# A change to a kernel

A Trainium2 kernel in raw Bass. Each change is traced through the code before it is run; then its result is given, and at the end why.

## The inputs

From the reference program:

~~~python
D_MODEL = 1024
BATCH = 1
SEQ = 256
DEPTH = 2
PLE_DIM = 256
D_FF = 2816
D_RNN = D_MODEL
RNN_BLOCKS = 16
RNN_BW = D_RNN // RNN_BLOCKS
CONV_W = 4
RG_C = 8.0
N_HEADS = 8
HEAD_DIM = 128
D_ATTN = N_HEADS * HEAD_DIM
Q_BLOCK = 128
N_IN = 2 * D_RNN + 3 * D_ATTN + N_HEADS + 2 * D_MODEL
EPS = 1e-6
GRID_W = 64
CTX_LEN = 256
CONV_WIDTH = 31
CONV_PAD = (CONV_WIDTH - 1) // 2
N_Q_HEADS = 16
N_KV_HEADS = 4
HEAD_DIM_2 = 64
WINDOW = 128
BLOCK = 128
ROPE_BASE = 10000.0
NORM_EPS = 1e-6
N_MOD = 9
N_CONV_LAYERS = (DEPTH + 1) // 2
N_ATTN_LAYERS = DEPTH // 2
Q_DIM = N_Q_HEADS * HEAD_DIM_2
KV_DIM = N_KV_HEADS * HEAD_DIM_2
_drawn_inputs = setup_inputs
def setup_inputs(seed=0):
    out = dict(first_inputs(seed))
    for name, value in second_inputs(seed + 1).items():
        if name != "x":
            out[name + "_2"] = value
    return out
def setup_inputs(seed=0):
    import zlib
    import numpy as np
    out = dict(_drawn_inputs(seed))
    spreads = {}
    factors = {'merge_b': 8.0,
     'rg_ba': 24.613,
     'rg_bx': 8.0,
     'q_norm': 5.802,
     'k_norm': 6.455,
     'ple_norm': 4.62,
     'ple_b_gate': 8.0,
     'conv_pw1_b_2': 8.0,
     'conv_dw_b_2': 5.441,
     'conv_ln_g_2': 2.688,
     'conv_ln_b_2': 7.131,
     'conv_pw2_b_2': 4.57,
     'attn_sink_2': 8.0}
    for name, (base, spread) in spreads.items():
        noise = np.random.default_rng([zlib.crc32(name.encode()), seed]).standard_normal(out[name].shape)
        drawn = base * np.exp(spread * noise) if base else spread * noise
        out[name] = __import__('jax').numpy.asarray(drawn.astype(out[name].dtype))
    for name, factor in factors.items():
        out[name] = (out[name] * factor).astype(out[name].dtype)
    return out
~~~

## The kernel

This version passes the check below. Parts that the changes do not touch are left out, as marked.

~~~python
import numpy as np
import concourse.bass as bass
from concourse import mybir
F32 = mybir.dt.float32
F32R = mybir.dt.float32r
ALU = mybir.AluOpType
ACT = mybir.ActivationFunctionType
AX_X = mybir.AxisListType.X
P = 128
T = 256
D = 1024
C = D // P
DEPTH = 2
# ... lines 14 to 16 left out
HEADS = 8
PLE = 256
RNN_BW = 64
N_MOD = 9
QH, KVH, HD = 16, 4, 64
# ... lines 22 to 24 left out
NEG = -3.0e38
# ... lines 26 to 36 stand in the diff
K2_Q, K2_KV, K2_WO, K2_FFN4 = K2_L1 + FFN_B, K2_L1 + FFN_B + 4, K2_L1 + FFN_B + 6, K2_L1 + FFN_B + 10
K2_END = K2_FFN4 + FFN_B
class Unit:
    def __init__(self, q, k):
        self.q, self.k = q, k
        self.slot = k % 4
        self.par = k % 2
    def later(self, by):
        return Unit(self.q, self.k + by)
    def last(self):
        return isinstance(self.q, int) and 4 * self.q + self.k >= 4 * Q_SECOND + K2_END
    def raw_full(self):
        return (self.q + (self.k // 4 + 1)) * 32
    def raw_free(self):
        return self.q * 8 + (2 * self.k + 2)
    def split_free(self, t):
        return self.q * 8 + (2 * self.k + t + 1)
    def hi_done(self, t):
        return self.q * 8 + (2 * self.k + t + 1)
    def lo_done(self, t):
        return self.q * 8 + (2 * self.k + t + 9)
    def mm_done(self, t):
        return self.q * 8 + (2 * self.k + t + 5)
    def banks_free(self):
# ... lines 61 to 69 stand in the diff
    0, 8, 16, 32, 64, 72, 80, 88, 96, 104, 112, 120, 121)
R_LAYER = 122
R_FINAL, R_NORM, R_PW1B, R_DWB, R_LNG, R_LNB, R_PW2B, R_FING, R_C, R_CCTX = (
    0, 8, 56, 72, 80, 88, 96, 104, 112, 120)
# ... lines 74 to 80 stand in the diff
    i = np.arange(P)
# ... lines 82 to 87 stand in the diff
    inv = (np.float32(10000.0) ** (-np.arange(n_freq, dtype=np.float32) / np.float32(n_freq))).astype(np.float32)
# ... lines 89 to 102 left out
def build(nc, A, out):
# ... lines 104 to 112 left out
    with ctx:
        Xx = sb("Xx", [P, C, T])
        Xc = sb("Xc", [P, C, T])
# ... lines 116 to 125 left out
        raw = sb("raw", [P, 4, C, 256])
        wh = sb("wh", [P, 2, C, 256], F32R)
        wl = sb("wl", [P, 2, C, 256], F32R)
# ... lines 129 to 132 left out
        Tt = sb("Tt", [P, 2, 512])
        Pp = sb("Pp", [P, 2, 512])
        Ss = sb("Ss", [P, 512])
        Rr = sb("Rr", [P, 512])
        par = sb("par", [P, PAR_TILES, P])
        cur = sb("cur", [P, R_LAYER])
        half = sb("half", [P, R_LAYER])
        co = sb("co", [P, CO_N])
# ... lines 141 to 144 left out
        ones = sb("ones", [P, P])
        MOD = sb("MOD", [P, DEPTH, N_MOD * C, 2])
        cs = sb("cs", [P, C, 4], F32R)
        tiny = sb("tiny", [P, 64])
        S1 = sb("S1", [P, 3, C, 2])
        G1 = sb("G1", [P, 3, C, 2])
        eps = sb("eps", [P, 2])
# ... lines 152 to 170 left out
        ps = ctx.enter_context(nc.psum_tensor("ps", [P, 8, 512], F32))
        def sem(name):
            return ctx.enter_context(nc.semaphore(name))
        raw_full = [sem(f"raw_full{i}") for i in range(4)]
        hi_done, lo_done, mm_done = sem("hi_done"), sem("lo_done"), sem("mm_done")
        banks_free = [sem(f"banks_free{i}") for i in range(2)]
# ... lines 177 to 180 left out
        sq_done, ss_done, std_done, hp_done, hh_done, h_done = (
            sem(n) for n in ("sq_done", "ss_done", "std_done", "hp_done", "hh_done", "h_done"))
# ... lines 183 to 190 left out
        y_done, yh_done, ya_done = sem("y_done"), sem("yh_done"), sem("ya_done")
        rm_done, bc_done, qkn_done, s_done, nmax_done, exp_done, pn_done, tr_done, pt_done, pv_done, oh_done, \
            o_done = (sem(n) for n in ("rm_done", "bc_done", "qkn_done", "s_done", "nmax_done", "exp_done",
                                       "pn_done", "tr_done", "pt_done", "pv_done", "oh_done", "o_done"))
# ... lines 195 to 201 stand in the diff
        rot_mm, rot_done, dup_mm, dup_done, sink_mm, sink_done = (
            sem(n) for n in ("rot_mm", "rot_done", "dup_mm", "dup_done", "sink_mm", "sink_done"))
        s2_done, nm2_done, e2_done, pn2_done, tr2_done, pt2_done, pv2_done, oh2_done, o2_done = (
            sem(n) for n in ("s2_done", "nm2_done", "e2_done", "pn2_done", "tr2_done", "pt2_done", "pv2_done",
                             "oh2_done", "o2_done"))
        out_mm, out_copied, stored = sem("out_mm"), sem("out_copied"), sem("stored")
        def bank(u, t, n=512):
            return ps[:, 2 * u.par + t, 0:n]
        def pair(u):
# ... lines 211 to 216 stand in the diff
            yield 2, [(kind, i, Unit(q, k + 2 * len(order) + j)) for j, (kind, i) in enumerate(last)]
        def ada_index(s, g, i):
            return g * GROUP_ADA + (s * (ADA_UNITS // 2) + i)
# ... lines 220 to 332 left out
        def _(pe):
            pe.sem_inc(mm_done, 4)
            pe.sem_inc(rg_mm, 1)
            pe.sem_inc(f_mm, 1)
# ... lines 337 to 342 stand in the diff
                        pe.wait_ge(banks_free[u.par], u.banks_free())
# ... lines 344 to 354 stand in the diff
                    return lambda kc: buf[:, s, kc, :]
# ... lines 356 to 381 stand in the diff
                            done = fi * FC + g * 8
                            def ready(kc, done=done):
                                pe.wait_ge(f_done, done + (kc + 1))
# ... lines 385 to 390 stand in the diff
            for i, n in enumerate(PAR_ROWS):
                mm = nc.tensor.transpose(ps[:, i // 4, (i % 4) * P:(i % 4) * P + n], prow[0:n, i, :],
                                         ident[0:n, 0:n])
            mm.then_inc(turned, 1)
            nc.tensor.matmul(ps[:, 7, 0:QH], ones[0:1, :], tiny[0:1, 48:64], start=True, stop=True) \
                .then_inc(sink_mm, 1)
            def turn_tokens(src, bank0):
                for b in range(4):
                    for i in range(4):
                        mm = nc.tensor.transpose(ps[:, bank0 + b, i * P:(i + 1) * P],
                                                 src[:, i % 2, (2 * b + i // 2) * P:(2 * b + i // 2 + 1) * P], ident)
                    mm.then_inc(turned, 1)
# ... lines 403 to 414 stand in the diff
                for kc in range(C):
                    nc.tensor.matmul(ps[0:HEADS, 4, 0:T], wf[:, kc, :], Hh[:, 0, kc, :].bitcast(F32),
                                     start=(kc == 0), stop=False)
                    mm = nc.tensor.matmul(ps[0:HEADS, 4, 0:T], wf[:, kc, :], Hl[:, 0, kc, :].bitcast(F32),
# ... lines 419 to 500 left out
                for j in range(4):
# ... lines 502 to 508 left out
                    linear(u.later(1), part(Fh, T, 1), part(Fl, T, 1), T, ready=o_ready if j == 0 else None)
                def m_ready(kc):
# ... lines 511 to 539 stand in the diff
            for kc in range(C):
# ... lines 541 to 543 left out
                mm = nc.tensor.matmul(ps[:, 5, 0:T], ones[:], conv_c[:, kc, :], start=(kc == 0), stop=(kc == C - 1),
# ... lines 545 to 550 left out
            def z_ready(kc):
# ... lines 552 to 562 stand in the diff
                pe.wait_ge(banks_free[ue.par], ue.read_out())
# ... lines 564 to 607 left out
            for h in range(QH):
# ... lines 609 to 621 left out
                for kb in range(4):
                    o = ps[HD * (h % 2):HD * (h % 2) + HD, 6 + (h // 2) % 2, 0:T]
                    mm = nc.tensor.matmul(o, v2[:, kb, HD * (h // 4):HD * (h // 4) + HD],
                                          two(Tt[:, kb // 2, :])[:, kb % 2, :], start=(kb == 0), stop=(kb == 3))
                mm.then_inc(pv2_done, 1)
            def o2_ready(kc):
# ... lines 628 to 636 stand in the diff
                        kc = 4 * b + i
                        pe.wait_ge(final_done, kc + 1)
                        mm = nc.tensor.transpose(ps[:, 4 + 2 * n + b, i * P:(i + 1) * P],
                                                 Xx[:, kc, n * P:(n + 1) * P], ident)
# ... lines 641 to 674 stand in the diff
                    for s in range(n // T):
                        src = Pp[:, kc % 2, s * T:(s + 1) * T]
                        if shift is None:
                            ins = nc.scalar.activation(Hh[:, s, kc, :], src, ACT.Copy)
# ... lines 679 to 693 stand in the diff
                            src = Pp[:, u.par, 0:n] if n == T else two(Pp[:, u.par, :])
                            nc.scalar.activation(dst, src, ACT.Copy).then_inc(fh_done, 1)
            act.wait_ge(eps_there, 1)
            act.wait_ge(par_there, 1)
            nc.scalar.activation(tiny[:, 0:16], tiny[:, 16:32], ACT.Exp, scale=-1.0).then_inc(lam_exp, 1)
            nc.scalar.activation(tiny[:, 32:48], par[:, 2, R_C:R_C + 16], ACT.Tanh, scale=0.5).then_inc(c_tanh, 1)
# ... lines 700 to 716 stand in the diff
                    u = Unit(q, k + 4 + j)
                    hi(u.later(2), 0)
                    act.wait_ge(mm_done, u.mm_done(1))
                    nc.scalar.activation(two(Tt[:, u.par, :]), pair(u), ACT.Square).then_inc(gelu_sq, 1)
# ... lines 721 to 792 left out
                for j in range(4):
# ... lines 794 to 801 left out
                    for t in range(2):
                        r = R_MERGE + C + 2 * j + t
                        ins = nc.scalar.activation(Tt[:, j % 2, t * T:(t + 1) * T], bank(u, t, T), ACT.Tanh, scale=0.5,
# ... lines 805 to 808 left out
                    hi(u.later(2), 1)
                    act.wait_ge(mp_done, l * 4 + (j + 1))
# ... lines 811 to 842 stand in the diff
                act.wait_ge(mm_done, u.mm_done(1))
# ... lines 844 to 855 left out
            for kc in range(C):
# ... lines 857 to 861 left out
                nc.scalar.activation(Tt[:, kc % 2, T:512], Kb[:, kc, :], ACT.Tanh, scale=tiny[:, kc:kc + 1],
# ... lines 863 to 876 stand in the diff
                act.wait_ge(dup_mm, kv + 1)
                nc.scalar.activation(kdup[:, kv, :], ps[:, 6 + kv % 2, :], ACT.Copy).then_inc(dup_done, 1)
# ... lines 879 to 881 left out
            for h in range(QH):
# ... lines 883 to 891 left out
                for i in range(2):
                    if h >= 1:
                        act.wait_ge(pv2_done, h)
                    nc.scalar.activation(Tt[:, i, :], ps[:, 4 + i, :], ACT.Copy).then_inc(pt2_done, 1)
# ... lines 896 to 906 stand in the diff
                    nc.scalar.activation(otok[:, n, 512 * b:512 * (b + 1)], ps[:, 4 + 2 * n + b, :], ACT.Copy) \
                        .then_inc(out_copied, 1)
        @block.vector
        def _(dve):
            dve.sem_inc(lo_done, 8)
            dve.sem_inc(banks_free[0], 1)
            dve.sem_inc(banks_free[1], 1)
# ... lines 914 to 926 stand in the diff
            def rms(norm_i, n):
# ... lines 928 to 934 stand in the diff
                        x = (Xx, Xc)[s]
                        ins = stt(Pp[:, kc % 2, s * T:(s + 1) * T], x[:, kc, :], gain(kc, s), Rr[:, s * T:(s + 1) * T],
                                  ALU.mult, ALU.mult)
                    ins.then_inc(hp_done, 1)
                product(0)
                product(1)
                for kc in range(C):
                    dve.wait_ge(hh_done, hn * C + (kc + 1))
                    for s in range(n // T):
                        p, h = Pp[:, kc % 2, s * T:(s + 1) * T], Hh[:, s, kc, :].bitcast(F32)
                        if shift is None:
                            ins = V.tensor_tensor(Hl[:, s, kc, :], p, h, ALU.subtract)
                        else:
                            ins = stt(Hl[:, s, kc, :], p, shift(kc, s), h, ALU.add, ALU.subtract)
                    ins.then_inc(h_done, 1)
# ... lines 950 to 973 stand in the diff
                            dve.drain()
                            dve.wait_ge(mm_done, u.mm_done(1))
                            V.tensor_tensor(Pp[:, u.par, 0:n], Ss[:, 0:n], bank(u, 1, n), ALU.mult) \
                                .then_inc(banks_free[u.par], 1)
                        elif gate is None:
                            dve.wait_ge(mm_done, u.mm_done(1))
                            x = Xx[:, 2 * i:2 * i + 2, :]
                            stt(x, pair(u), 0.25, x, ALU.mult, ALU.add).then_inc(banks_free[u.par], 1)
# ... lines 982 to 988 stand in the diff
                                o, p, h = Fl[:, 0, i, :], Pp[:, u.par, 0:n], Fh[:, 0, i, :]
                            else:
                                o, p, h = Fl[:, 0:2, i, :], two(Pp[:, u.par, :]), Fh[:, 0:2, i, :]
                            V.tensor_tensor(o, p, h.bitcast(F32), ALU.subtract).then_inc(f_done, 1)
# ... lines 993 to 1040 left out
            V.tensor_tensor(cs[:, :, 2:4], Ss[:, 0:16].rearrange("p (s c) -> p c s", s=2), cs[:, :, 0:2].bitcast(F32),
                            ALU.subtract).then_inc(c_there, 1)
            V.tensor_copy(tiny[:, 16:32], ps[:, 7, 0:QH])
            for b in range(4):
# ... lines 1045 to 1053 stand in the diff
                q = l * Q_LAYER
                V.tensor_copy(cur[:], par[:, bass.ds(l, 1), 0:R_LAYER].rearrange("p l f -> p (l f)"))
# ... lines 1056 to 1065 stand in the diff
                    dve.wait_ge(mm_done, u.mm_done(1))
                    for s in range(4):
                        for t in range(2):
                            kc = 2 * j + t
                            tap = cur[:, R_CONV + 8 * (3 - s) + kc:R_CONV + 8 * (3 - s) + kc + 1]
                            if s == 0:
                                ins = V.tensor_scalar(Xc[:, kc, :], bank(u, t, T), tap,
# ... lines 1073 to 1210 left out
                for j in range(4):
                    u = Unit(q, k + 36 + j)
                    lo(u.later(2), 0)
# ... lines 1214 to 1226 stand in the diff
                    ue, u = u, u.later(1)
                    lo(u.later(2), 0)
                    dve.wait_ge(banks_free[ue.par], ue.read_out())
                    dve.wait_ge(mm_done, u.mm_done(1))
                    stt(two(Ss[:]), two(Tt[:, j % 2, :]), 1.0, pair(u), ALU.add, ALU.mult)
# ... lines 1232 to 1238 stand in the diff
                stt(Xx[:, kc, :], Xx[:, kc, :], par[:, 2, R_FINAL + kc:R_FINAL + kc + 1], Rr[:, 0:T], ALU.mult, ALU.mult)
# ... lines 1240 to 1255 left out
            def gain(i):
                return lambda kc, s: S1[:, i, kc, s:s + 1]
            def gate(i):
                return lambda kc, s: G1[:, i, kc, s:s + 1]
            def shift(l, i):
                return lambda kc, s: MOD[:, l, (3 * i) * C + kc, s:s + 1]
# ... lines 1262 to 1264 left out
            V.tensor_scalar(par[:, 3, :], par[:, 3, :], 0.5, None, ALU.mult)
# ... lines 1266 to 1274 stand in the diff
                lo(u.later(2), 0)
# ... lines 1276 to 1333 left out
            for j in range(4):
                u = Unit(q, K2_PW2 + j)
# ... lines 1336 to 1349 stand in the diff
                dve.drain()
# ... lines 1351 to 1407 left out
            for j in range(4):
                u = Unit(q, K2_WO + j)
# ... lines 1410 to 1417 stand in the diff
                stt(Xx[:, kc, :], Xx[:, kc, :], par[:, 2, R_FING + kc:R_FING + kc + 1], Rr[:, 0:T], ALU.mult, ALU.mult) \
# ... lines 1419 to 1436 left out
~~~

## The check

Each version is built for the chip and then run in the instruction-level simulator with its race detector on. The run must end, and the outputs must be finite and agree with the reference within bounds. A version can fail by a data race, a semaphore race, a deadlock, NaN or inf, wrong values, a read of memory that it has not written, or a refusal by the build. The simulator fills memory that was never written with NaN and refuses most reads of bytes that still belong to an earlier tile. The race detector takes semaphore waits and drains, with what follows from them, as order. Queue order serves between TensorE's matmuls and transposes, except in the row-tile case below; on another engine it does not order a compute instruction's write after an earlier compute instruction's read, whatever the distance. It also counts as data races, when nothing orders them, two engines on one PSUM bank and 32-partition quadrant, reads included; two matmuls from different row tiles of one tiling mode into one bank and quadrant; and two Pool instructions in which different Q7 cores both read or both write the same 16 partitions, the cores being counted from each operand's start partition. A wait on an engine's compute instruction covers its earlier compute instructions. Most reads of SBUF or PSUM bytes last written under another tensor's name are refused, padding included.

## Change 1, to the kernel above

~~~diff
--- before.py
+++ after.py
@@ -26,11 +26,11 @@
 GELU_C = 0.7978845608028654
 GELU_A = 0.044715
 ADA_UNITS = N_MOD * D // 256
-GROUP_ADA = 4
+GROUP_ADA = 8
 FFN_A = 52
 FFN_B = 34
 K_MIX, K_FFN2, K_PLE, K_LAYER = FFN_A, FFN_A + 40, 2 * FFN_A + 40, 2 * FFN_A + 48
-assert ADA_UNITS == 2 * (2 * GROUP_ADA + 10) and K_LAYER % 4 == 0
+assert ADA_UNITS == 2 * (2 * GROUP_ADA + 2) and K_LAYER % 4 == 0
 Q_LAYER = K_LAYER // 4
 Q_SECOND = DEPTH * Q_LAYER
 K2_CONV, K2_PW2, K2_FFN2, K2_L1 = FFN_B, FFN_B + 8, FFN_B + 12, 2 * FFN_B + 12
@@ -61,9 +61,9 @@
         return self.q * 2 + (self.k // 2 + 1)
     def read_out(self):
         return self.q * 2 + (self.k // 2 + 2)
-FULL_GROUP = [("G", 0), ("G", 1), ("A", 0), ("G", 2), ("G", 3), ("A", 1), ("G", 4), ("G", 5), ("A", 2),
-              ("G", 6), ("G", 7), ("A", 3), ("O", 0), ("O", 1), ("O", 2), ("O", 3)]
-LAST_GROUP = [x for i in range(10) for x in ((("G", i) if i < 6 else ("O", i - 6)), ("A", i))]
+FULL_GROUP = [("G", 0)] + [x for i in range(1, 8) for x in (("G", i), ("A", i - 1))] \
+    + [("O", 0), ("A", 7), ("O", 1), ("O", 2), ("O", 3)]
+LAST_GROUP = [("G", 0), ("G", 1), ("A", 0)] + [("G", i) for i in range(2, 6)] + [("O", i) for i in range(4)] + [("A", 1)]
 PLAIN_FULL = [x for x in FULL_GROUP if x[0] != "A"]
 PLAIN_LAST = [x for x in LAST_GROUP if x[0] != "A"]
 R_FFN1, R_MIX, R_MERGE, R_CONV, R_CONVB, R_BA, R_BX, R_LAM, R_FFN2, R_PLE, R_PLEB, R_QN, R_KN = (
@@ -74,7 +74,7 @@
 PAR_TILES = 7
 PAR_ROWS = (R_LAYER, R_LAYER, 128, 128, (TAPS - 16) * 8, 72, 72)
 PAR_LOADS = 2 * 13 + 10 + 2 + 2
-CO_IDENT, CO_LOW, CO_UP, CO_PICK, CO_N = 0, 128, 256, 384, 384 + 32
+CO_IDENT, CO_LOW, CO_UP, CO_PICK, CO_SUM, CO_N = 0, 128, 256, 384, 416, 418
 RO_COS, RO_SIN, RO_ROT, RO_DUP, RO_N = 0, 256, 512, 640, 896
 def shape_constants():
     co = np.zeros((P, CO_N), np.float32)
@@ -82,6 +82,8 @@
     co[:, CO_IDENT:CO_IDENT + P] = np.eye(P)
     co[:, CO_LOW:CO_LOW + P] = np.where(i[None, :] <= i[:, None], 0.0, NEG)
     co[:, CO_UP:CO_UP + P] = np.where(i[None, :] >= i[:, None], 0.0, NEG)
+    for r in range(4):
+        co[r, CO_SUM + r % 2] = 1.0
     co[:, CO_PICK + 15] = 1.0
     ro = np.zeros((P, RO_N), np.float32)
     n_freq = HD // 4
@@ -195,7 +197,7 @@
         gb_tanh, mp_done, mh_done, m_done = sem("gb_tanh"), sem("mp_done"), sem("mh_done"), sem("m_done")
         p_in, p_turned, pth_done, p_there, pg_tanh = (
             sem(n) for n in ("p_in", "p_turned", "pth_done", "p_there", "pg_tanh"))
-        mod_there, ro_in = sem("mod_there"), sem("ro_in")
+        mod_turned, mod_there, ro_in = sem("mod_turned"), sem("mod_there"), sem("ro_in")
         cv_tanh, cv_done, mu_mm, cen_done, csq_done, var_mm, cstd_done, z_done, zt_done, zp_done, zh_done, z_there = (
             sem(n) for n in ("cv_tanh", "cv_done", "mu_mm", "cen_done", "csq_done", "var_mm", "cstd_done",
                              "z_done", "zt_done", "zp_done", "zh_done", "z_there"))
@@ -211,6 +213,8 @@
             return ps[:, 2 * u.par:2 * u.par + 2, 0:T]
         def two(ap):
             return ap.rearrange("p (s n) -> p s n", s=2)
+        def tile_of(w, t, mod):
+            return w[:, 4 * t:4 * t + 4, :] if mod else w[:, :, P * t:P * t + P]
         def groups_of(eng, q, k, order, last):
             with eng.Fori(0, 2) as g:
                 yield g, [(kind, i, Unit(q + g * (len(order) // 4), k + j)) for j, (kind, i) in enumerate(order)]
@@ -337,6 +341,22 @@
             def out_of(u, t, n):
                 return bank(u, t, n) if n == T else two(bank(u, t))
             def linear(u, xh, xl, n, kc_n=C, ready=None, tiles=(0, 1)):
+                def products(kc, t):
+                    w = slice(P * t, P * t + P)
+                    o = out_of(u, t, n)
+                    nc.tensor.matmul(o, wh[:, u.par, kc, w], xh(kc), start=(kc == 0), stop=False)
+                    nc.tensor.matmul(o, wh[:, u.par, kc, w], xl(kc), start=False, stop=False)
+                    return nc.tensor.matmul(o, wl[:, u.par, kc, w], xh(kc), start=False, stop=(kc == kc_n - 1))
+                if ready is not None and len(tiles) == 2:
+                    pe.wait_ge(lo_done, u.lo_done(1))
+                    pe.wait_ge(banks_free[u.par], u.banks_free())
+                    for kc in range(kc_n):
+                        ready(kc)
+                        for t in tiles:
+                            mm = products(kc, t)
+                            if kc == kc_n - 1:
+                                mm.then_inc(mm_done, 1)
+                    return
                 for t in tiles:
                     pe.wait_ge(lo_done, u.lo_done(t))
                     if t == 0:
@@ -344,11 +364,7 @@
                     for kc in range(kc_n):
                         if ready is not None and t == 0:
                             ready(kc)
-                        w = slice(P * t, P * t + P)
-                        o = out_of(u, t, n)
-                        nc.tensor.matmul(o, wh[:, u.par, kc, w], xh(kc), start=(kc == 0), stop=False)
-                        nc.tensor.matmul(o, wh[:, u.par, kc, w], xl(kc), start=False, stop=False)
-                        mm = nc.tensor.matmul(o, wl[:, u.par, kc, w], xh(kc), start=False, stop=(kc == kc_n - 1))
+                        mm = products(kc, t)
                     mm.then_inc(mm_done, 1)
             def part(buf, n, s=0):
                 if n == T:
@@ -356,26 +372,34 @@
                 return lambda kc: buf[:, 0:2, kc, :]
             def h_ready(norm):
                 return lambda kc: pe.wait_ge(h_done, norm * C + (kc + 1))
-            def norm_sums(norm, n):
-                for kc in range(C):
-                    pe.wait_ge(sq_done, norm * C + (kc + 1))
-                    nc.tensor.matmul(ps[:, 4, 0:n], ones[:], Tt[:, kc % 2, 0:n], start=(kc == 0),
-                                     stop=(kc == C - 1)).then_inc(ss_done, 1)
+            def sums(norm, i, n):
+                pe.wait_ge(sq_done, norm * 4 + (i + 1))
+                for t in range(2):
+                    o = ps[:, 4, 0:T] if n == T else two(ps[:, 4, :])
+                    sq = Tt[:, i % 2, t * T:(t + 1) * T] if n == T else Tt[:, :, t * T:(t + 1) * T]
+                    mm = nc.tensor.matmul(o, ones[:], sq, start=(i == 0 and t == 0), stop=(i == 3 and t == 1))
+                mm.then_inc(ss_done, 1)
             def modulation(u):
+                o = ps[0:4, 2 * u.par, 0:256]
                 for t in range(2):
                     pe.wait_ge(lo_done, u.lo_done(t))
                     if t == 0:
                         pe.wait_ge(banks_free[u.par], u.banks_free())
-                    for kc in range(C):
-                        w = slice(P * t, P * t + P)
-                        nc.tensor.matmul(bank(u, t, 4), wh[:, u.par, kc, w], cs[:, kc, :], start=(kc == 0), stop=False)
-                        mm = nc.tensor.matmul(bank(u, t, 4), wl[:, u.par, kc, w], cs[:, kc, :], start=False,
-                                              stop=(kc == C - 1))
+                    for kc in range(4 * t, 4 * t + 4):
+                        nc.tensor.matmul(o, cs[:, kc, :], wh[:, u.par, kc, :], start=(kc == 0), stop=False)
+                        mm = nc.tensor.matmul(o, cs[:, kc, :], wl[:, u.par, kc, :], start=False, stop=(kc == C - 1))
                     mm.then_inc(mm_done, 1)
-            def ffn(q, k, fi, hn, n, order, last):
+            def turn_modulation(u):
+                pe.wait_ge(banks_free[u.par], u.read_out())
+                for t in range(2):
+                    a = 4 * u.par + 2 * t
+                    mm = nc.tensor.matmul(ps[:, 5, a:a + 2], Pp[0:4, u.par, T + P * t:T + P * (t + 1)],
+                                          co[0:4, CO_SUM:CO_SUM + 2], start=True, stop=True)
+                mm.then_inc(mod_turned, 1)
+            def ffn(q, k, fi, hn, n, order, last, after):
                 for g, units in groups_of(pe, q, k, order, last):
                     held = 8 if not isinstance(g, int) else GROUPS[2]
-                    for kind, i, u in units:
+                    for j, (kind, i, u) in enumerate(units):
                         if kind == "G":
                             linear(u, part(Hh, n), part(Hl, n), n, ready=h_ready(hn) if i == 0 else None)
                         elif kind == "O":
@@ -385,6 +409,14 @@
                             linear(u, part(Fh, n), part(Fl, n), n, held, ready if i == 0 else None)
                         else:
                             modulation(u)
+                        if j >= 1 and units[j - 1][0] == "A":
+                            turn_modulation(units[j - 1][2])
+                        if isinstance(g, int) and j >= 1 and units[j - 1][0] == "O":
+                            sums(after, units[j - 1][1], n)
+                if units[-1][0] == "A":
+                    turn_modulation(units[-1][2])
+                else:
+                    sums(after, 3, n)
             pe.wait_ge(small_in, 48)
             pe.wait_ge(ones_there, 1)
             pe.wait_ge(par_in, 16 * PAR_LOADS)
@@ -403,12 +435,12 @@
             pe.wait_ge(tok_in, 16)
             turn_tokens(xtok, 2)
             pe.wait_ge(c_there, 1)
+            for i in range(4):
+                sums(0, i, T)
             with pe.Fori(0, DEPTH) as l:
                 q = l * Q_LAYER
-                norm_sums(l * 4, T)
-                ffn(q, 0, l * 2, l * 4, T, FULL_GROUP, LAST_GROUP)
+                ffn(q, 0, l * 2, l * 4, T, FULL_GROUP, LAST_GROUP, l * 4 + 1)
                 k = K_MIX
-                norm_sums(l * 4 + 1, T)
                 for j in range(8):
                     linear(Unit(q, k + j), part(Hh, T), part(Hl, T), T, ready=h_ready(l * 4 + 1) if j == 0 else None)
                 pe.wait_ge(wf_in, l * 16 + 16)
@@ -511,29 +543,32 @@
                     pe.wait_ge(m_done, l * 4 + (kc // 2 + 1))
                 for j in range(4):
                     linear(Unit(q, k + 36 + j), part(Hh, T, 1), part(Hl, T, 1), T, ready=m_ready if j == 0 else None)
-                norm_sums(l * 4 + 2, T)
-                ffn(q, K_FFN2, l * 2 + 1, l * 4 + 2, T, FULL_GROUP, LAST_GROUP)
+                    if j >= 1:
+                        sums(l * 4 + 2, j - 1, T)
+                sums(l * 4 + 2, 3, T)
+                ffn(q, K_FFN2, l * 2 + 1, l * 4 + 2, T, FULL_GROUP, LAST_GROUP, l * 4 + 3)
                 pe.wait_ge(p_in, l * 16 + 16)
                 for i in range(4):
                     mm = nc.tensor.transpose(ps[:, 7, i * P:(i + 1) * P], ptok[:, i % 2, (i // 2) * P:(i // 2 + 1) * P],
                                              ident)
                 mm.then_inc(p_turned, 1)
-                norm_sums(l * 4 + 3, T)
                 for j in range(4):
                     u = Unit(q, K_PLE + 2 * j)
                     linear(u, part(Hh, T), part(Hl, T), T, ready=h_ready(l * 4 + 3) if j == 0 else None)
+                    if j >= 1:
+                        sums(l * 4 + 4, j - 1, T)
                     if j == 0:
                         pe.wait_ge(p_there, l + 1)
                     linear(u.later(1), part(Fh, T, 1), part(Fl, T, 1), T, PLE // P)
+                sums(l * 4 + 4, 3, T)
             q = Q_SECOND
-            norm_sums(8, T)
             pe.wait_ge(std_done, 9)
             pe.wait_ge(tok_in, 32)
             turn_tokens(ctok, 4)
             pe.wait_ge(turned_out, 8)
-            norm_sums(9, 512)
-            ffn(q, 0, 4, 8, 512, PLAIN_FULL, PLAIN_LAST)
-            norm_sums(10, 512)
+            for i in range(4):
+                sums(9, i, 512)
+            ffn(q, 0, 4, 8, 512, PLAIN_FULL, PLAIN_LAST, 10)
             for j in range(C):
                 linear(Unit(q, K2_CONV + j), part(Hh, 512), part(Hl, 512), 512, ready=h_ready(9) if j == 0 else None)
             conv_x, conv_c = Qb, Kb
@@ -552,11 +587,11 @@
                 pe.wait_ge(z_there, kc + 1)
             for j in range(4):
                 linear(Unit(q, K2_PW2 + j), part(Fh, 512), part(Fl, 512), 512, ready=z_ready if j == 0 else None)
-            norm_sums(11, 512)
-            ffn(q, K2_FFN2, 5, 10, 512, PLAIN_FULL, PLAIN_LAST)
-            norm_sums(12, 512)
-            ffn(q, K2_L1, 6, 11, 512, PLAIN_FULL, PLAIN_LAST)
-            norm_sums(13, 512)
+                if j >= 1:
+                    sums(11, j - 1, 512)
+            sums(11, 3, 512)
+            ffn(q, K2_FFN2, 5, 10, 512, PLAIN_FULL, PLAIN_LAST, 12)
+            ffn(q, K2_L1, 6, 11, 512, PLAIN_FULL, PLAIN_LAST, 13)
             pe.wait_ge(ro_in, 16)
             def rotate(i, src):
                 ue = Unit(q, K2_Q + i)
@@ -628,9 +663,10 @@
                 pe.wait_ge(o2_done, kc + 1)
             for j in range(4):
                 linear(Unit(q, K2_WO + j), part(Fh, T), part(Fl, T), T, ready=o2_ready if j == 0 else None)
-            norm_sums(14, T)
-            ffn(q, K2_FFN4, 7, 13, T, PLAIN_FULL, PLAIN_LAST)
-            norm_sums(15, T)
+                if j >= 1:
+                    sums(14, j - 1, T)
+            sums(14, 3, T)
+            ffn(q, K2_FFN4, 7, 13, T, PLAIN_FULL, PLAIN_LAST, 15)
             for n in range(2):
                 for b in range(2):
                     for i in range(4):
@@ -641,34 +677,42 @@
                     mm.then_inc(out_mm, 1)
         @block.scalar
         def _(act):
-            def hi(u, t):
+            def hi(u, t, mod=False, other=False):
                 if u.last():
                     return
                 if t == 0:
                     act.wait_ge(raw_full[u.slot], u.raw_full())
-                act.wait_ge(mm_done, u.split_free(t))
-                w = slice(P * t, P * t + P)
-                nc.scalar.activation(wh[:, u.par, :, w], raw[:, u.slot, :, w], ACT.Copy).then_inc(hi_done, 1)
+                act.wait_ge(mm_done, u.split_free(1 if other else t))
+                nc.scalar.activation(tile_of(wh[:, u.par], t, mod), tile_of(raw[:, u.slot], t, mod), ACT.Copy) \
+                    .then_inc(hi_done, 1)
             def tanh_table():
                 nc.scalar.activation(eps[:, 1:2], eps[:, 0:1], ACT.Tanh)
+            def root_table():
+                nc.scalar.activation(eps[:, 1:2], eps[:, 0:1], ACT.Sqrt)
             def stream(u):
                 hi(u.later(2), 0)
                 hi(u.later(2), 1)
-            def norm(norm_i, n, u, with_h=None, shift=None):
+            def squares(norm_i, i, n, u=None):
+                if i == 3:
+                    root_table()
                 if u is not None:
                     act.wait_ge(banks_free[u.par], u.read_out())
-                for kc in range(C):
-                    if kc >= 2:
-                        act.wait_ge(ss_done, norm_i * C + (kc - 1))
-                    ins = nc.scalar.activation(Tt[:, kc % 2, 0:T], Xx[:, kc, :], ACT.Square)
-                    if n > T:
-                        ins = nc.scalar.activation(Tt[:, kc % 2, T:n], Xc[:, kc, :], ACT.Square)
-                    ins.then_inc(sq_done, 1)
-                act.wait_ge(ss_done, norm_i * C + C)
+                if n == T:
+                    if i >= 2:
+                        act.wait_ge(ss_done, norm_i * 4 + (i - 1))
+                    ins = nc.scalar.activation(two(Tt[:, i % 2, :]), Xx[:, 2 * i:2 * i + 2, :], ACT.Square)
+                else:
+                    if i >= 1:
+                        act.wait_ge(ss_done, norm_i * 4 + i)
+                    nc.scalar.activation(two(Tt[:, 0, :]), Xx[:, 2 * i:2 * i + 2, :], ACT.Square)
+                    ins = nc.scalar.activation(two(Tt[:, 1, :]), Xc[:, 2 * i:2 * i + 2, :], ACT.Square)
+                ins.then_inc(sq_done, 1)
+            def norm(norm_i, n, with_h=None, shift=None, late=None):
+                act.wait_ge(ss_done, norm_i * 4 + 4)
                 nc.scalar.activation(Rr[:, 0:n], ps[:, 4, 0:n], ACT.Sqrt, bias=eps[:, 0:1], scale=1.0 / D) \
                     .then_inc(std_done, 1)
-                tanh_table()
                 if with_h is None:
+                    tanh_table()
                     return
                 for kc in range(C):
                     act.wait_ge(hp_done, with_h * C + (kc + 1))
@@ -679,15 +723,25 @@
                         else:
                             ins = nc.scalar.activation(Hh[:, s, kc, :], src, ACT.Identity, bias=shift(kc, s))
                     ins.then_inc(hh_done, 1)
-            def ffn(q, k, fi, n, order, last):
+                tanh_table()
+                hi(late, 1)
+            def ffn(q, k, fi, n, order, last, after):
                 for g, units in groups_of(act, q, k, order, last):
-                    for kind, i, u in units:
-                        hi(u.later(2), 0)
+                    for j, (kind, i, u) in enumerate(units):
+                        mod = j + 2 < len(units) and units[j + 2][0] == "A"
+                        hi(u.later(2), 0, mod, mod or kind == "A")
                         if kind == "G":
                             act.wait_ge(mm_done, u.mm_done(0))
                             nc.scalar.activation(Tt[:, u.par, 0:n], bank(u, 0, n), ACT.Tanh, scale=0.5) \
                                 .then_inc(tanh_done, 1)
-                        hi(u.later(2), 1)
+                        if kind == "O" and isinstance(g, int):
+                            squares(after, i, n, u)
+                        if not isinstance(g, int) or j < len(units) - 1:
+                            hi(u.later(2), 1, mod, mod or kind == "A")
+                        if kind == "A":
+                            act.wait_ge(mm_done, u.mm_done(1))
+                            nc.scalar.activation(Pp[0:4, u.par, T:2 * T], ps[0:4, 2 * u.par, 0:256], ACT.Copy) \
+                                .then_inc(banks_free[u.par], 1)
                         if kind == "G":
                             act.wait_ge(banks_free[u.par], u.read_out())
                             dst = Fh[:, 0, i, :] if n == T else Fh[:, 0:2, i, :]
@@ -700,17 +754,19 @@
             act.wait_ge(c_prod, 1)
             nc.scalar.activation(cs[:, :, 0:2], Ss[:, 0:16].rearrange("p (s c) -> p c s", s=2), ACT.Copy) \
                 .then_inc(c_hi, 1)
-            for n in range(2):
-                for t in range(2):
-                    hi(Unit(0, n), t)
+            hi(Unit(0, 0), 0)
+            hi(Unit(0, 0), 1)
+            hi(Unit(0, 1), 0)
             act.wait_ge(x_there, 1)
+            for i in range(4):
+                squares(0, i, T)
             with act.Fori(0, DEPTH) as l:
                 q = l * Q_LAYER
                 act.wait_ge(cur_there, l + 1)
-                norm(l * 4, T, Unit(q, -1), l * 4)
-                ffn(q, 0, l * 2, T, FULL_GROUP, LAST_GROUP)
+                norm(l * 4, T, l * 4, late=Unit(q, 1))
+                ffn(q, 0, l * 2, T, FULL_GROUP, LAST_GROUP, l * 4 + 1)
                 k = K_MIX
-                norm(l * 4 + 1, T, Unit(q, k - 1 - 1), l * 4 + 1)
+                norm(l * 4 + 1, T, l * 4 + 1, late=Unit(q, k + 1))
                 for j in range(4):
                     stream(Unit(q, k + j))
                 for j in range(4):
@@ -811,32 +867,44 @@
                     nc.scalar.activation(Hh[:, 1, 2 * j:2 * j + 2, :], two(Pp[:, j % 2, :]), ACT.Copy) \
                         .then_inc(mh_done, 1)
                 for j in range(4):
-                    stream(Unit(q, k + 36 + j))
-                norm(l * 4 + 2, T, Unit(q, K_FFN2 - 1), l * 4 + 2)
-                ffn(q, K_FFN2, l * 2 + 1, T, FULL_GROUP, LAST_GROUP)
+                    u = Unit(q, k + 36 + j)
+                    hi(u.later(2), 0)
+                    squares(l * 4 + 2, j, T, u)
+                    if j < 3:
+                        hi(u.later(2), 1)
+                norm(l * 4 + 2, T, l * 4 + 2, late=Unit(q, K_FFN2 + 1))
+                ffn(q, K_FFN2, l * 2 + 1, T, FULL_GROUP, LAST_GROUP, l * 4 + 3)
+                norm(l * 4 + 3, T, l * 4 + 3, late=Unit(q, K_PLE + 1))
                 act.wait_ge(p_turned, l + 1)
                 nc.scalar.activation(Fh[:, 1, 0:2, :], two(ps[:, 7, :]), ACT.Copy).then_inc(pth_done, 1)
-                norm(l * 4 + 3, T, Unit(q, K_PLE - 2), l * 4 + 3)
                 for j in range(4):
                     u = Unit(q, K_PLE + 2 * j)
                     hi(u.later(2), 0)
                     hi(u.later(2), 1)
                     act.wait_ge(mm_done, u.mm_done(1))
+                    if j >= 2:
+                        act.wait_ge(ss_done, (l * 4 + 4) * 4 + (j - 1))
                     for t in range(2):
                         r = R_PLEB + 2 * j + t
                         ins = nc.scalar.activation(Tt[:, j % 2, t * T:(t + 1) * T], bank(u, t, T), ACT.Tanh, scale=0.5,
                                                    bias=half[:, r:r + 1])
                     ins.then_inc(banks_free[u.par], 1)
-                    stream(u.later(1))
+                    u = u.later(1)
+                    hi(u.later(2), 0)
+                    squares(l * 4 + 4, j, T, u)
+                    if j < 3:
+                        hi(u.later(2), 1)
             q = Q_SECOND
             def shift(l, i):
                 return lambda kc, s: MOD[:, l, (3 * i) * C + kc, s:s + 1]
-            norm(8, T, Unit(q, -1))
+            norm(8, T)
             act.wait_ge(x_normed, 1)
+            for i in range(4):
+                squares(9, i, 512)
             act.wait_ge(mod_there, 1)
-            norm(9, 512, None, 8, shift(0, 0))
-            ffn(q, 0, 4, 512, PLAIN_FULL, PLAIN_LAST)
-            norm(10, 512, Unit(q, K2_CONV - 1), 9, shift(0, 1))
+            norm(9, 512, 8, shift(0, 0), late=Unit(q, 1))
+            ffn(q, 0, 4, 512, PLAIN_FULL, PLAIN_LAST, 10)
+            norm(10, 512, 9, shift(0, 1), late=Unit(q, K2_CONV + 1))
             for j in range(C):
                 u = Unit(q, K2_CONV + j)
                 hi(u.later(2), 0)
@@ -863,14 +931,20 @@
                                      bias=tiny[:, 8 + kc:9 + kc]).then_inc(zt_done, 1)
                 act.wait_ge(zp_done, kc + 1)
                 nc.scalar.activation(Fh[:, 0:2, kc, :], two(Pp[:, kc % 2, :]), ACT.Copy).then_inc(zh_done, 1)
-            for j in range(4):
-                stream(Unit(q, K2_PW2 + j))
-            norm(11, 512, Unit(q, K2_FFN2 - 1), 10, shift(0, 2))
-            ffn(q, K2_FFN2, 5, 512, PLAIN_FULL, PLAIN_LAST)
+            def adding_units(k, n, after):
+                for j in range(4):
+                    u = Unit(q, k + j)
+                    hi(u.later(2), 0)
+                    squares(after, j, n, u)
+                    if j < 3:
+                        hi(u.later(2), 1)
+            adding_units(K2_PW2, 512, 11)
+            norm(11, 512, 10, shift(0, 2), late=Unit(q, K2_FFN2 + 1))
+            ffn(q, K2_FFN2, 5, 512, PLAIN_FULL, PLAIN_LAST, 12)
             act.wait_ge(mod_there, 2)
-            norm(12, 512, Unit(q, K2_L1 - 1), 11, shift(1, 0))
-            ffn(q, K2_L1, 6, 512, PLAIN_FULL, PLAIN_LAST)
-            norm(13, 512, Unit(q, K2_Q - 1), 12, shift(1, 1))
+            norm(12, 512, 11, shift(1, 0), late=Unit(q, K2_L1 + 1))
+            ffn(q, K2_L1, 6, 512, PLAIN_FULL, PLAIN_LAST, 13)
+            norm(13, 512, 12, shift(1, 1), late=Unit(q, K2_Q + 1))
             for j in range(6):
                 stream(Unit(q, K2_Q + j))
             for kv in range(KVH):
@@ -896,11 +970,10 @@
                 if h % 2 == 0 and h >= 2:
                     head2_out(h // 2 - 1)
             head2_out(QH // 2 - 1)
-            for j in range(4):
-                stream(Unit(q, K2_WO + j))
-            norm(14, T, Unit(q, K2_FFN4 - 1), 13, shift(1, 2))
-            ffn(q, K2_FFN4, 7, T, PLAIN_FULL, PLAIN_LAST)
-            norm(15, T, Unit(q, K2_END - 1))
+            adding_units(K2_WO, T, 14)
+            norm(14, T, 13, shift(1, 2), late=Unit(q, K2_FFN4 + 1))
+            ffn(q, K2_FFN4, 7, T, PLAIN_FULL, PLAIN_LAST, 15)
+            norm(15, T)
             for n in range(2):
                 for b in range(2):
                     act.wait_ge(out_mm, 2 * n + b + 1)
@@ -914,13 +987,12 @@
             V = nc.vector
             def stt(o, in0, scalar, in1, op0, op1):
                 return V.scalar_tensor_tensor(out=o, in0=in0, scalar=scalar, in1=in1, op0=op0, op1=op1)
-            def lo(u, t):
+            def lo(u, t, mod=False):
                 if u.last():
                     return
                 dve.wait_ge(hi_done, u.hi_done(t))
-                w = slice(P * t, P * t + P)
-                V.tensor_tensor(wl[:, u.par, :, w], raw[:, u.slot, :, w], wh[:, u.par, :, w].bitcast(F32),
-                                ALU.subtract).then_inc(lo_done, 1)
+                V.tensor_tensor(tile_of(wl[:, u.par], t, mod), tile_of(raw[:, u.slot], t, mod),
+                                tile_of(wh[:, u.par], t, mod).bitcast(F32), ALU.subtract).then_inc(lo_done, 1)
             def stream(u):
                 lo(u.later(2), 0)
                 lo(u.later(2), 1)
@@ -928,7 +1000,7 @@
                 dve.wait_ge(std_done, norm_i + 1)
                 V.reciprocal(Rr[:, 0:n], Rr[:, 0:n])
                 dve.drain()
-            def norm(norm_i, n, hn, gain, shift=None):
+            def norm(norm_i, n, hn, gain, shift=None, late=None):
                 rms(norm_i, n)
                 def product(kc):
                     for s in range(n // T):
@@ -950,24 +1022,22 @@
                     if kc + 2 < C:
                         dve.drain()
                         product(kc + 2)
-            def modulation(u, l, idx, turn):
-                lo(u.later(2), 0)
-                dve.wait_ge(mm_done, u.mm_done(1))
-                t2 = ps[:, 2 * u.par:2 * u.par + 2, :]
-                tmp = tiny[:, 48 + 4 * turn:52 + 4 * turn].rearrange("p (t s) -> p t s", t=2)
-                V.tensor_copy(tmp, t2[:, :, 0:2])
-                dve.drain()
-                V.tensor_tensor(MOD[:, bass.ds(l, 1), bass.ds(idx * 2, 2), :].rearrange("p l t s -> p (l t) s"),
-                                t2[:, :, 2:4], tmp, ALU.add).then_inc(banks_free[u.par], 1)
-                lo(u.later(2), 1)
+                lo(late, 1)
+            def keep_modulation(u, l, idx):
+                dve.wait_ge(mod_turned, l * ADA_UNITS + (idx + 1))
+                V.tensor_scalar(MOD[:, bass.ds(l, 1), bass.ds(idx * 2, 2), :].rearrange("p l t s -> p (l t) s"),
+                                ps[:, 5, 4 * u.par:4 * u.par + 4].rearrange("p (t s) -> p t s", t=2), 1.0, None,
+                                ALU.mult)
             def ffn(q, k, fi, n, order, last, gate=None, ada=None):
                 for g, units in groups_of(dve, q, k, order, last):
-                    for kind, i, u in units:
+                    for j, (kind, i, u) in enumerate(units):
+                        mod = j + 2 < len(units) and units[j + 2][0] == "A"
+                        lo(u.later(2), 0, mod)
+                        if j >= 2 and units[j - 2][0] == "A":
+                            keep_modulation(units[j - 2][2], ada[0], ada_index(ada[1], g, units[j - 2][1]))
                         if kind == "A":
-                            modulation(u, ada[0], ada_index(ada[1], g, i), i % 2)
-                            continue
-                        lo(u.later(2), 0)
-                        if kind == "G":
+                            pass
+                        elif kind == "G":
                             done = fi * FC + g * 8
                             dve.wait_ge(tanh_done, done + (i + 1))
                             stt(Ss[:, 0:n], Tt[:, u.par, 0:n], 1.0, bank(u, 0, n), ALU.add, ALU.mult)
@@ -982,7 +1052,8 @@
                         else:
                             dve.wait_ge(mm_done, u.mm_done(1))
                             add_gated(u, i, n, gate)
-                        lo(u.later(2), 1)
+                        if not isinstance(g, int) or j < len(units) - 1:
+                            lo(u.later(2), 1, mod)
                         if kind == "G":
                             dve.wait_ge(fh_done, done + (i + 1))
                             if n == T:
@@ -1045,9 +1116,9 @@
                 dve.wait_ge(turned, b + 2)
                 V.tensor_copy(Xx[:, 2 * b:2 * b + 2, :], two(ps[:, 2 + b, :])).then_inc(turned_out, 1)
             dve.drain().then_inc(x_there, 1)
-            for n in range(2):
-                for t in range(2):
-                    lo(Unit(0, n), t)
+            lo(Unit(0, 0), 0)
+            lo(Unit(0, 0), 1)
+            lo(Unit(0, 1), 0)
             def layer_gain(r):
                 return lambda kc, s: cur[:, r + kc:r + kc + 1]
             with dve.Fori(0, DEPTH) as l:
@@ -1056,10 +1127,11 @@
                 V.tensor_copy(tiny[0:HEADS, 12:13], fb[:, bass.ds(l, 1)])
                 dve.drain()
                 V.tensor_scalar(half[:], cur[:], 0.5, None, ALU.mult).then_inc(cur_there, 1)
-                norm(l * 4, T, l * 4, layer_gain(R_FFN1))
+                norm(l * 4, T, l * 4, layer_gain(R_FFN1), late=Unit(q, 1))
                 ffn(q, 0, l * 2, T, FULL_GROUP, LAST_GROUP, ada=(l, 0))
                 k = K_MIX
-                norm(l * 4 + 1, T, l * 4 + 1, layer_gain(R_MIX))
+                norm(l * 4 + 1, T, l * 4 + 1, layer_gain(R_MIX), late=Unit(q, k + 1))
+                keep_modulation(Unit(q, k - 1), l, ada_index(0, 2, 1))
                 for j in range(4):
                     u = Unit(q, k + j)
                     lo(u.later(2), 0)
@@ -1214,13 +1286,15 @@
                     dve.wait_ge(mm_done, u.mm_done(1))
                     x = Xx[:, 2 * j:2 * j + 2, :]
                     stt(x, pair(u), 0.25, x, ALU.mult, ALU.add).then_inc(banks_free[u.par], 1)
-                    lo(u.later(2), 1)
-                norm(l * 4 + 2, T, l * 4 + 2, layer_gain(R_FFN2))
+                    if j < 3:
+                        lo(u.later(2), 1)
+                norm(l * 4 + 2, T, l * 4 + 2, layer_gain(R_FFN2), late=Unit(q, K_FFN2 + 1))
                 ffn(q, K_FFN2, l * 2 + 1, T, FULL_GROUP, LAST_GROUP, ada=(l, 1))
+                norm(l * 4 + 3, T, l * 4 + 3, layer_gain(R_PLE), late=Unit(q, K_PLE + 1))
+                keep_modulation(Unit(q, K_PLE - 1), l, ada_index(1, 2, 1))
                 dve.wait_ge(pth_done, l + 1)
                 V.tensor_tensor(Fl[:, 1, 0:2, :], two(ps[:, 7, :]), Fh[:, 1, 0:2, :].bitcast(F32), ALU.subtract) \
                     .then_inc(p_there, 1)
-                norm(l * 4 + 3, T, l * 4 + 3, layer_gain(R_PLE))
                 for j in range(4):
                     u = Unit(q, K_PLE + 2 * j)
                     stream(u)
@@ -1232,7 +1306,8 @@
                     dve.drain()
                     x = Xx[:, 2 * j:2 * j + 2, :]
                     stt(x, two(Ss[:]), 0.5, x, ALU.mult, ALU.add).then_inc(banks_free[u.par], 1)
-                    lo(u.later(2), 1)
+                    if j < 3:
+                        lo(u.later(2), 1)
             q = Q_SECOND
             rms(8, T)
             for kc in range(C):
@@ -1266,9 +1341,9 @@
             V.tensor_scalar(par[:, 4, 0:PAR_ROWS[4]], par[:, 4, 0:PAR_ROWS[4]], 0.5, None, ALU.mult)
             V.memset(upad[:], 0.0)
             dve.drain()
-            norm(9, 512, 8, gain(0), shift(0, 0))
+            norm(9, 512, 8, gain(0), shift(0, 0), Unit(q, 1))
             ffn(q, 0, 4, 512, PLAIN_FULL, PLAIN_LAST, gate(0))
-            norm(10, 512, 9, gain(1), shift(0, 1))
+            norm(10, 512, 9, gain(1), shift(0, 1), Unit(q, K2_CONV + 1))
             conv = (Qb, Kb)
             for j in range(C):
                 u = Unit(q, K2_CONV + j)
@@ -1336,14 +1411,15 @@
                 lo(u.later(2), 0)
                 dve.wait_ge(mm_done, u.mm_done(1))
                 add_gated(u, j, 512, gate(1))
-                lo(u.later(2), 1)
-            norm(11, 512, 10, gain(2), shift(0, 2))
+                if j < 3:
+                    lo(u.later(2), 1)
+            norm(11, 512, 10, gain(2), shift(0, 2), Unit(q, K2_FFN2 + 1))
             ffn(q, K2_FFN2, 5, 512, PLAIN_FULL, PLAIN_LAST, gate(2))
             dve.drain()
             layer_consts(1)
-            norm(12, 512, 11, gain(0), shift(1, 0))
+            norm(12, 512, 11, gain(0), shift(1, 0), Unit(q, K2_L1 + 1))
             ffn(q, K2_L1, 6, 512, PLAIN_FULL, PLAIN_LAST, gate(0))
-            norm(13, 512, 12, gain(1), shift(1, 1))
+            norm(13, 512, 12, gain(1), shift(1, 1), Unit(q, K2_Q + 1))
             cos, sin = ro[:, RO_COS:RO_COS + T], ro[:, RO_SIN:RO_SIN + T]
             def rotated(i, tiles):
                 dve.wait_ge(rot_mm, i + 1)
@@ -1410,8 +1486,9 @@
                 lo(u.later(2), 0)
                 dve.wait_ge(mm_done, u.mm_done(1))
                 add_gated(u, j, T, gate(1))
-                lo(u.later(2), 1)
-            norm(14, T, 13, gain(2), shift(1, 2))
+                if j < 3:
+                    lo(u.later(2), 1)
+            norm(14, T, 13, gain(2), shift(1, 2), Unit(q, K2_FFN4 + 1))
             ffn(q, K2_FFN4, 7, T, PLAIN_FULL, PLAIN_LAST, gate(2))
             rms(15, T)
             for kc in range(C):
~~~

### Trace

1. The diff in order.
- Constants: `GROUP_ADA` 8, new group orders, `CO_SUM` columns 416:418 of `co`.
- Names: semaphore `mod_turned`, helper `tile_of`.
- PE: `linear` interleaves its two tiles when it has `ready`. `norm_sums` becomes `sums` (bank 4). `modulation` writes `ps[0:4, 2*par, 0:256]`. `turn_modulation` reads `Pp[0:4, par, T:2T]` and writes bank 5. Sums move behind the adding units.
- ACT: `hi` gains `mod` and `other`. `squares` is split off from `norm`, `late` is added, and A units are copied to `Pp`.
- DVE: `lo` gains `mod`. `keep_modulation` reads bank 5 into `MOD`, and the last `lo` of each phase moves into `norm`.

2. Do the counts agree? FULL_GROUP runs G0, G1, A0, G2, A1, G3, A2, G4, A3, G5, A4, G6, A5, G7, A6, O0, A7, O1, O2, O3, which is 20 units. LAST_GROUP has 12. 20+20+12 = 52 = FFN_A. ADA_UNITS = 36 = 2*(16+2). The plain orders have 12, 12 and 10 units, in all 34. `ada_index` runs 0..15, then 16 and 17, with the second half starting at 18. All agree.

3. Is the modulation arithmetic legal? Stationary `cs[:, kc, :]` is [128,4] and moving `wh` is [128,256], both F32R, and the output is 4 partitions by 256 columns in one bank. Rows 0,1 hold the high parts and 2,3 the low. `co[r, CO_SUM + r % 2]` adds rows 0+2 and 1+3. The turn takes [4,128] by [4,2] into [128,2]. Each turn matmul is its own start/stop group, so a cleared bit costs nothing. Values are right if the ordering holds.

4. Can `hi` overwrite weights still read when the split direction changes? `split_free(t)` for unit k equals `mm_done(t)` of unit k-2. A modulation half covers kc 4t..4t+3 over all columns and so crosses both column halves. `hi(u.later(2), 0, mod, mod or kind == "A")` waits for `split_free(1)` in either direction. `lo` follows `hi_done`, so `wl` has the same cover. Positions 0 and 1 of every group are G, so no mode crosses a boundary. Closed.

5. Do skipped second halves return? The last FFN unit leaves out `later(2)` tile 1, which is tile 1 of the next phase's second unit. The `late` arguments are Unit(q, 1), k+1, K_FFN2+1, K_PLE+1, K2_CONV+1, K2_FFN2+1, K2_L1+1, K2_Q+1 and K2_FFN4+1. The last skip is K2_END+1, where `last()` returns early. PLE unit 7 skips the next layer's unit 1, and norm 8 leaves it to norm 9. The `hi_done` and `lo_done` order is kept.

6. Can the interleaved `linear` deadlock? At the start of a phase it waits `lo_done(1)` of the phase's first unit. That `lo` belongs to the second last unit of the previous phase, which is not skipped. The tiles go to banks 2par and 2par+1, and `mm_done` gets its two increments in order. For `o_ready`, part of the surroundings is left out.

7. Does `squares` wait in a circle? With n = 512 and i = 1 it waits `ss_done >= 4*norm+1`. PE issues that sum after O1's linear, whose weights ACT split two units earlier. With n = T and i = 2 the wait is `4*norm+1`, one unit earlier still. In PLE, the tanh for j = 2 waits for the sum of j = 0 before reusing `Tt[:, 0]`. No circle.

8. Does the ACT copy into `Pp[0:4, 0, T:512]` meet the earlier turn's read? ACT waits `mm_done` of the new A unit's tile 1, and that PE instruction comes after the earlier turn. A wait on an engine's compute instruction covers its earlier compute instructions. `Pp[:, par, 0:T]` of G units is disjoint.

9. Is bank 5 protected between one turn and the next? PE position 3 does linear(G2), then turn(A0). PE position 5 does linear(G3), then turn(A1). DVE reads A0's result at position 4, after `lo` of unit 6 tile 0: `if j >= 2 and units[j - 2][0] == "A": keep_modulation(...)`. A0 and A1 sit at k = 2 and 4, both par 0, so both use `ps[:, 5, 0:4]`. `mod_turned` orders turn(A0) before keep(A0). The open question is what orders keep(A0) before turn(A1).

10. PE's waits up to turn(A1), with q = 0:
- linear(G3), k = 5, needs `lo_done` 8+10+1 = 19 and 20, from DVE position 3.
- It needs `banks_free[1] >= 3`: initial 1, unit 1, unit 3. The last comes from DVE position 3.
- turn(A1) needs `banks_free[0] >= read_out()` = 4: initial 1, units 0 and 2, then unit 4. Unit 4's increment is ACT's copy.
None is a DVE instruction at or after keep(A0).

11. Could ACT carry the order indirectly? At position 4 ACT runs `hi` for unit 6, waiting `raw_full` and `mm_done`, then waits `mm_done` of A1 and copies. At position 3 it waits `banks_free` of unit 3, again DVE position 3. The refill of unit 6's slot needs `raw_free()` = 14, which is unit 2's `lo` tile 1, and that is long past. The load loop itself is left out, but this formula asks nothing newer. `keep_modulation` increments no semaphore, and the next DVE increment after it is the later `lo` of unit 6 tile 1, which PE first needs at unit 6, after turn(A1).

12. So the DVE read of bank 5 at position 4 and PE's write of the same columns after position 5 have no edge. The pattern repeats for A1/A2 through A5/A6. By the Trainium skill's PSUM page, a TensorE write and a VectorE read of one bank and quadrant must be guarded by a semaphore, as the chip does not arbitrate. A long linear usually separates them in time, but nothing enforces it.

13. Bank 4 for comparison: `sums` of the next norm waits `sq_done`, increased by ACT after its own Sqrt read of bank 4. It is ordered.

14. Weighing: counts, shapes, weight buffers, `late` halves and waits close. The unguarded reuse of bank 5 appears in the first FFN of layer 0, on every schedule as a missing order. The forecast is a data race between `keep_modulation` and the next `turn_modulation`.

Verdict before the run: it fails with a data race (chance of passing: 10 in 100).

### Result

The version failed with a data race.

~~~text
PsumBankConflict: PSUM bank conflict (core 0): PE WRITE(ps) and the earlier DVE READ(ps) both use PSUM bank 5, partitions 0-31, and nothing orders them: the earlier instruction is DVE instruction #78 and engine PE is only synchronized with DVE instructions through #75.
Prior Instruction I-18862 : DVE TensorScalarPtr out=[dt.float32@MOD_77_set:R[DVE_tmp_18860][[288, 128], [1, 4]]] in=[dt.float32@ps_set+2560:[[4096, 128], [1, 4]], 1] op0=AluOpType.mult reverse0=False op1=AluOpType.bypass reverse1=False apply_transpose=False is_tensor_scalar_addr=False is_scalar_tensor_tensor=False is_tensor_tensor_scan=False negate_second_output=False 
Current Instruction I-2874 :  PE Matmult wait:S[banks_free0]>=R[PE_tmp_2871] out=[dt.float32@ps_set+2560:[[4096, 128], [1, 2]]] in=[dt.float32@co_72_set+416:[[418, 4], [1, 2]], dt.float32@Pp_66_set+256:[[1024, 4], [1, 128]]] start_tensor_calc=True stop_tensor_calc=True tile_size=(32, 128) tile_position=(0, 0) 
~~~

## Trying a fix

Steps 9 to 12 found this: DVE #78 is `keep_modulation`, its bank 5 read unordered before the PE turn, PE being synchronized only through #75. The repair must put each keep before a DVE increment that precedes the next turn; the existing `lo` of tile 1 serves, without another semaphore.

~~~diff
--- before.py
+++ after.py
@@ -1034,6 +1034,4 @@
                         mod = j + 2 < len(units) and units[j + 2][0] == "A"
                         lo(u.later(2), 0, mod)
-                        if j >= 2 and units[j - 2][0] == "A":
-                            keep_modulation(units[j - 2][2], ada[0], ada_index(ada[1], g, units[j - 2][1]))
                         if kind == "A":
                             pass
@@ -1053,4 +1051,6 @@
                             dve.wait_ge(mm_done, u.mm_done(1))
                             add_gated(u, i, n, gate)
+                        if j >= 1 and units[j - 1][0] == "A":
+                            keep_modulation(units[j - 1][2], ada[0], ada_index(ada[1], g, units[j - 1][1]))
                         if not isinstance(g, int) or j < len(units) - 1:
                             lo(u.later(2), 1, mod)
~~~

The keep of A0 now precedes `lo` of unit 5 tile 1, which PE awaits in linear(G3) before turn(A1); the same spacing holds for every later pair within FULL_GROUP. DVE waits earlier for `mod_turned`, but turn(A0) needs only linear(G2) and ACT's copy at position 2, so no circle forms. The `mod_turned` counts stay. The main risk is a second fault in this large change that the first one hid. Chance of passing: 77 in 100.

The patched version passed the check.

The pass confirms that the earlier keep orders each bank 5 read before the next turn, and that waiting sooner on `mod_turned` closes no circle; the patched version was not run on a chip. The patch cures the fault without a new semaphore or a second bank. DVE now waits for each turn that the `ffn` loop keeps one position earlier: for A0 before it splits tile 1 of unit 5, where it used to be tile 1 of unit 6. Moving the keep was not the only repair, although the text before the run says "must": an increment on `keep_modulation` itself, on which PE waits before the next turn, would give the same order.

## Why change 1 failed

The rule is the check's and the Trainium skill's PSUM page's: two engines on one bank and quadrant need an order. Before the change DVE read each unit's own banks and then incremented `banks_free`, on which PE waited before writing them again. A chip lacks the failing version's order too: an overlap raises `PSUM_COLLISION`, and a late DVE would read A1's values.

The trace in hindsight. The forecast was right, by the true cause; steps 9 to 12 decided it.

Step 12 is short by one pair: "repeats for A1/A2 through A5/A6". A6/A7 has it too: the failing version keeps A6 at DVE position 16, while turn A7 follows `linear` of unit 17, split at position 15, and unit 16's `banks_free[0]` increment comes from ACT. The moved keep covers this pair as well.

Step 11 rested on the left-out load loop and said so; the message's bound of #75 agrees with it. Step 6 left the surroundings of `o_ready` open. The simulator pass of the patched version, which keeps the interleaved `linear`, the `late` halves and the `squares` waits, settles those doubts for the check.

To carry over. When a result moves to a fixed PSUM bank reused by each unit, check that the writer's next turn waits for the read itself or for a later compute instruction or drain of the reader's engine; an index by parity helps only if consecutive users differ in it and land in different banks or different 32-partition quadrants, and each reuse of the same place still needs its wait.
